# A change to a kernel

A Trainium2 kernel in Tile. Each change is traced through the code before it is run; then its result is given, and at the end why.

## The inputs

From the reference program:

~~~python
D_MODEL = 1024
BATCH = 1
SEQ = 256
DEPTH = 2
RWKV_HEADS = 8
RWKV_HEAD_DIM = 64
RWKV_WIDTH = RWKV_HEADS * RWKV_HEAD_DIM
DECAY_LORA = 64
AAA_LORA = 64
GATE_LORA = 128
RWKV_GN_EPS = 64e-5
RWKV_COLS = 3 * RWKV_WIDTH + DECAY_LORA + AAA_LORA + GATE_LORA
CONF_WIDTH = 256
CONF_CONV_WIDTH = 31
CONF_COLS = 2 * CONF_WIDTH
SHORT_WIDTH = 256
SHORT_CONV_WIDTH = 3
SHORT_COLS = 3 * SHORT_WIDTH
N_BRANCHES = 3
GATE_COLS = N_BRANCHES * D_MODEL
IN_COLS = RWKV_COLS + CONF_COLS + SHORT_COLS + GATE_COLS
D_FF = 2816
N_EXPERTS = 8
TOP_K = 2
EXPERT_FF = 2816
MOE_BLOCK = 256
LN_EPS = 1e-5
kernel_name = "hybrid_rwkv7_conformer_shortconv_moe_deepnorm"
~~~

The reference program's inputs, by name, type and shape:

~~~text
x: float32 [1, 256, 1024]
w_in: float32 [2, 1024, 6144]
rwkv_mu: float32 [2, 1792]
rwkv_w0: float32 [2, 512]
rwkv_w2: float32 [2, 64, 512]
rwkv_a0: float32 [2, 512]
rwkv_a2: float32 [2, 64, 512]
rwkv_g2: float32 [2, 128, 512]
rwkv_k_k: float32 [2, 512]
rwkv_k_a: float32 [2, 512]
rwkv_r_k: float32 [2, 8, 64]
rwkv_ln_g: float32 [2, 512]
rwkv_ln_b: float32 [2, 512]
rwkv_w_o: float32 [2, 512, 1024]
conf_dw: float32 [2, 31, 256]
conf_dw_b: float32 [2, 256]
conf_ln_g: float32 [2, 256]
conf_ln_b: float32 [2, 256]
conf_w_o: float32 [2, 256, 1024]
short_dw: float32 [2, 3, 256]
short_w_o: float32 [2, 256, 1024]
w_out: float32 [2, 1024, 1024]
ln1_g: float32 [2, 1024]
ln1_b: float32 [2, 1024]
ffn_w_gate: float32 [1, 1024, 2816]
ffn_w_up: float32 [1, 1024, 2816]
ffn_w_down: float32 [1, 2816, 1024]
moe_router: float32 [1, 1024, 8]
moe_w_gate: float32 [1, 8, 1024, 2816]
moe_w_up: float32 [1, 8, 1024, 2816]
moe_w_down: float32 [1, 8, 2816, 1024]
ln2_g: float32 [2, 1024]
ln2_b: float32 [2, 1024]
~~~

## The kernel

This version passes the check below. Parts that the changes do not touch are left out, as marked.

~~~python
import math
from contextlib import ExitStack
import numpy as np
import concourse.bass as bass
import concourse.bacc as bacc
import concourse.tile as tile
from concourse import mybir
from concourse.bass_utils import run_bass_kernel_spmd
F32 = mybir.dt.float32
F32R = mybir.dt.float32r
U32 = mybir.dt.uint32
I32 = mybir.dt.int32
AF = mybir.ActivationFunctionType
OP = mybir.AluOpType
AX = mybir.AxisListType
PSUM = bass.MemoryType.PSUM
D = 1024
T = 256
DEPTH = 2
NH = 8
CH = 4
FF = 2816
NE = 8
NJ = FF // 256
ALPHA = (2.0 * DEPTH) ** 0.25
# ... lines 26 to 43 left out
def pack(inp):
# ... lines 45 to 91 left out
    wst = np.stack(units)
# ... lines 93 to 104 left out
    lnp = np.stack([np.stack([f[n + "_g"][l], f[n + "_b"][l]]) for l in range(DEPTH) for n in ("ln1", "ln2")])
    router = f["moe_router"][0].reshape(8, 128, NE).transpose(1, 0, 2)
    arr = {
        "xtok": x.reshape(2, 128, D),
        "xT": x.T.reshape(8, 128, T).transpose(1, 0, 2),
        "wst": wst, "par": par, "lora": lora, "lnp": lnp, "router": router,
    }
    return {k: np.ascontiguousarray(v) for k, v in arr.items()}
class Net:
    A_TAGS = ("a", "Pi", "QR", "XV", "r", "k", "kk", "v", "RH")
    def __init__(self, ctx, tc, A, out, dbg=None, stop=None):
        self.ctx, self.tc, self.nc, self.A, self.out = ctx, tc, tc.nc, A, out
        self.dbg, self.stop = dbg or {}, stop
        nc = tc.nc
        self.unit = 0
        self.cst = ctx.enter_context(tc.tile_pool(name="cst", bufs=1))
        self.act = ctx.enter_context(tc.tile_pool(name="act", bufs=1))
        self.ring = ctx.enter_context(tc.tile_pool(name="ring", bufs=RING))
        self.hl = ctx.enter_context(tc.tile_pool(name="hl", bufs=HL))
        self.psA = ctx.enter_context(tc.tile_pool(name="psA", bufs=3, space=PSUM))
        self.psB = ctx.enter_context(tc.tile_pool(name="psB", bufs=5, space=PSUM))
        self.rings = [(self.ring, RING)]
        self.hls = [(self.hl, HL)]
        self.nhl = 0
    def dump(self, name, ap):
        if name in self.dbg:
            self.nc.sync.dma_start(self.dbg[name], ap)
    def pa(self):
        return self.psA.tile([128, 512], F32, name="pa")
    def pb(self):
        return self.psB.tile([128, 512], F32, name="pb")
    def fetch(self):
        pool = self.pick(self.rings, self.unit)
        raw = pool.tile([128, 2048], F32, name="raw")
        self.nc.sync.dma_start(raw, self.A["wst"][self.unit])
        self.unit += 1
        return raw
# ... lines 142 to 147 left out
    def split(self, src):
        pool = self.pick(self.hls, self.nhl)
        self.nhl += 1
        hi = pool.tile([128, 1024], F32R, name="hi")
        self.nc.scalar.copy(hi, src)
        lo = pool.tile([128, 1024], F32R, name="lo")
        self.nc.vector.tensor_sub(lo, src, hi)
        return hi, lo
    def halves(self):
        raw = self.fetch()
        for h in range(2):
            yield self.split(raw[:, h * 1024:(h + 1) * 1024])
    def mm3(self, out, lh, ll, rh, rl, start, stop):
        mm = self.nc.tensor.matmul
        mm(out, lhsT=lh, rhs=rh, start=start, stop=False)
        mm(out, lhsT=lh, rhs=rl, start=False, stop=False)
        mm(out, lhsT=ll, rhs=rh, start=False, stop=stop)
    def stt(self, out, a, s, b, op0=OP.mult, op1=OP.add):
        self.nc.vector.scalar_tensor_tensor(out, a, s, b, op0=op0, op1=op1)
    def hilo(self, pool, src, shape, name, bufs=None):
        hi = pool.tile(shape, F32R, name=name + "h", bufs=bufs)
        lo = pool.tile(shape, F32R, name=name + "l", bufs=bufs)
        self.nc.scalar.copy(hi, src)
        self.nc.vector.tensor_sub(lo, src, hi)
        return hi, lo
    def constants(self):
        with self.tc.tile_pool(name="tmpc", bufs=1, side="right") as tp:
            self.constants_(tp)
    def constants_(self, tp):
        nc, cst, A = self.nc, self.cst, self.A
        jp = tp.tile([128, 128], I32, name="jp")
        nc.gpsimd.iota(jp, pattern=[[1, 128]], base=0, channel_multiplier=-1)
# ... lines 180 to 186 stand in the diff
        nc.gpsimd.iota(si, pattern=[[0, 1]], base=0, channel_multiplier=1)
        tf = tp.tile([128, 128], F32, name="tf")
        nc.vector.tensor_copy(tf, ti)
        pf = tp.tile([128, 1], F32, name="pf")
        nc.vector.tensor_copy(pf, si)
        half = tp.tile([128, 1], F32, name="half")
        nc.vector.tensor_scalar(half, pf, 64.0, None, op0=OP.is_ge)
        sf = tp.tile([128, 1], F32, name="sf")
        self.stt(sf, half, -64.0, pf)
        mask = cst.tile([128, 128], F32, name="mask")
        self.mask = mask
        nc.vector.tensor_scalar(mask[:, 0:64], tf[:, 0:64], sf, None, op0=OP.is_gt)
        nc.vector.tensor_scalar(mask[:, 64:128], tf[:, 0:64], sf, None, op0=OP.is_ge)
        sb = tp.tile([128, 1], F32, name="sb")
        ci = tp.tile([128, 1], I32, name="ci")
        nc.vector.tensor_single_scalar(ci, si, 4, op=OP.logical_shift_right)
        nc.vector.tensor_single_scalar(ci, ci, 3, op=OP.bitwise_and)
        nc.vector.tensor_copy(sb, ci)
        tb = tp.tile([128, 64], F32, name="tb")
        tbi = tp.tile([128, 64], I32, name="tbi")
        nc.gpsimd.iota(tbi, pattern=[[1, 4], [0, 16]], base=0, channel_multiplier=0)
        nc.vector.tensor_copy(tb, tbi)
        m1 = cst.tile([128, 64], F32, name="m1")
        m2 = cst.tile([128, 64], F32, name="m2")
        s2 = tp.tile([128, 1], F32, name="s2")
        t2 = tp.tile([128, 64], F32, name="t2")
        nc.vector.tensor_scalar(s2, sb, 2.0, None, op0=OP.is_ge)
        nc.vector.tensor_scalar(t2, tb, 2.0, None, op0=OP.is_ge)
        nc.vector.tensor_scalar(m2, t2, s2, None, op0=OP.is_gt)
        nc.vector.tensor_scalar(m1, tb, sb, None, op0=OP.is_gt)
        nc.vector.tensor_sub(m1, m1, m2)
        self.m1, self.m2 = m1, m2
        self.od = cst.tile([128, 1], F32, name="od")
        nc.vector.tensor_single_scalar(ci, si, 1, op=OP.bitwise_and)
        nc.vector.tensor_copy(self.od, ci)
        self.ev = cst.tile([128, 1], F32, name="ev")
        nc.vector.tensor_scalar(self.ev, self.od, -1.0, 1.0, op0=OP.mult, op1=OP.add)
        self.nev = cst.tile([128, 1], F32, name="nev")
        nc.vector.tensor_scalar(self.nev, self.ev, -1.0, None, op0=OP.mult)
        eyei = tp.tile([128, 256], I32, name="eyei")
        nc.gpsimd.iota(eyei, pattern=[[1, 16], [-1, 16]], base=0, channel_multiplier=0)
        self.eye = cst.tile([128, 16, 16], F32, name="eye")
        nc.vector.tensor_scalar(self.eye.rearrange("p a b -> p (a b)"), eyei, 0.0, None, op0=OP.is_equal)
        self.bd = cst.tile([128, 128], F32, name="bd")
# ... lines 231 to 233 left out
        self.bdm = cst.tile([128, 128], F32, name="bdm")
        nc.vector.tensor_scalar(self.bdm, self.bd, 1.0 / 64.0, None, op0=OP.mult)
        self.hs = cst.tile([128, 4, 8], F32, name="hs")
# ... lines 237 to 240 left out
        self.hsm = cst.tile([128, 4, 8], F32, name="hsm")
        nc.vector.tensor_scalar(self.hsm, self.hs, 1.0 / 64.0, None, op0=OP.mult)
        pt = self.pb()
        self.hsT = cst.tile([8, 4, 128], F32, name="hsT")
        for i in range(4):
            nc.tensor.transpose(pt[0:8, i * 128:(i + 1) * 128], self.hs[:, i, :], self.ident)
        nc.scalar.copy(self.hsT.rearrange("p a b -> p (a b)"), pt[0:8, :])
        self.onc = cst.tile([128, 128], F32, name="onc")
        nc.vector.memset(self.onc, 1.0 / 256.0)
        self.rst = cst.tile([128, 256], F32, name="rst")
        nc.vector.memset(self.rst, 1.0)
        nc.vector.memset(self.rst.rearrange("p (c t) -> p c t", t=64)[:, :, 0:1], 0.0)
        self.Sbd = [cst.tile([128, 4, 2, 64], F32, name=f"Sbd{i}") for i in range(2)]
        for t in self.Sbd:
            nc.vector.memset(t, 0.0)
        self.eps = cst.tile([128, 2], F32, name="eps")
        nc.vector.memset(self.eps[:, 0:1], LN_EPS)
# ... lines 258 to 267 left out
    def load_x(self):
        nc, A = self.nc, self.A
        with self.tc.tile_pool(name="xin", bufs=1) as xp:
            xf = xp.tile([128, 8, T], F32, name="xf")
            nc.scalar.dma_start(xf, A["xT"])
            self.xTh = self.act.tile([128, 8, T], F32R, name="xTh")
            self.xTl = self.act.tile([128, 8, T], F32R, name="xTl")
# ... lines 275 to 284 left out
        ps = self.pa()
        for c, hl in enumerate(self.halves()):
            self.proj(ps[:, c * 256:(c + 1) * 256], hl)
        return ps
    def mixer(self, l):
        nc, tc = self.nc, self.tc
        W, WA_ = self.rwb, self.rw
        def t4(name, dt=F32, bufs=None):
            return (WA_ if name in self.A_TAGS else W).tile([128, 4, T], dt, name=name, bufs=bufs)
        lora = self.ring.tile([128, 2048], F32, name="raw")[:, 0:1024]
        nc.sync.dma_start(lora, self.A["lora"][l])
        dst = {"r": t4("r"), "k": t4("k"), "v": t4("v")}
# ... lines 297 to 299 left out
            t = W.tile([128, T], F32, name="sh", bufs=2)
# ... lines 301 to 306 left out
        Pi = t4("Pi")
        g = t4("g")
        def lora_part():
# ... lines 310 to 313 left out
            for i in range(0, 4, 2):
# ... lines 315 to 318 left out
                for j in range(2):
                    nc.scalar.activation(a[:, i + j], ps[:, j * T:(j + 1) * T], AF.Sigmoid,
                                         bias=self.p(l, "a0", i + j))
            for i in range(0, 4, 2):
# ... lines 323 to 326 left out
                for j in range(2):
                    nc.scalar.activation(sig[:, i + j], ps[:, j * T:(j + 1) * T], AF.Sigmoid,
                                         bias=self.p(l, "w0", i + j))
# ... lines 330 to 352 left out
        kk = t4("kk")
# ... lines 354 to 357 left out
        ps = self.pb()
# ... lines 359 to 363 left out
        QR = WA_.tile([128, 4, CH, 2, 64], F32, name="QR")
        BK = [W.tile([128, 4, 2, 64], F32, name="BK", bufs=5) for _ in range(CH)]
# ... lines 366 to 368 left out
            t = W.tile([128, T], F32, name="sh", bufs=2)
# ... lines 370 to 394 left out
        XV = WA_.tile([128, CH, NH, 64], F32, name="XV")
# ... lines 396 to 412 left out
        M = W.tile([128, 2, 2, NH, 128], F32, name="M")
# ... lines 414 to 423 left out
        for c in range(CH):
# ... lines 425 to 427 left out
            BKt.append(W.tile([128, NH, 64], F32, name="BK", bufs=5))
            nc.scalar.copy(BKt[c].rearrange("p h t -> p (h t)"), ps)
        self.dump(f"M{l}", M)
        y = WA_.tile([128, 16, 32], F32, name="kk")
        for q in range(4):
            par = 1 if q < 2 else 0
            src = M[32 * q:32 * q + 32, par].rearrange("p c h t -> p (c h) t")
            src = src[:, :, 32 * (q % 2):32 * (q % 2) + 32].rearrange("p s (b t) -> p t s b", b=2)
# ... lines 436 to 440 left out
        tmp = W.tile([128, 256], F32, name="tmpT")
# ... lines 442 to 446 left out
        TT = WA_.tile([128, 16, 64], F32, name="r")
# ... lines 448 to 450 left out
        for dstT, view in ((TT, "p t s -> p t s"), (TN, "p t s -> p s t")):
            E = WA_.tile([128, 16, 2, 16], F32, name="RH")
            src = Tm if dstT is TT else Tm.rearrange("p t s -> p s t")
# ... lines 454 to 477 left out
        U = W.tile([128, 16, 64], F32, name="tmp", bufs=2)
        for b, ps in enumerate(sysmm(LT[0], TN)):
# ... lines 480 to 486 left out
        U = W.tile([128, 16, 64], F32, name="tmp", bufs=2)
        for b, ps in enumerate(sysmm(LT[1], TN)):
# ... lines 489 to 496 left out
        for c in range(CH):
# ... lines 498 to 517 left out
            if c + 1 < CH:
# ... lines 519 to 524 left out
                pv = ps[:, 0:256].rearrange("p (a t) -> p a t", a=4)
# ... lines 526 to 556 left out
        ps = self.pb()
        for i in range(4):
            nc.tensor.matmul(ps[0:8, 0:T], lhsT=self.hsm[:, i], rhs=sq[:, i], start=i == 0, stop=i == 3)
        rs = W.tile([8, T], F32, name="d2")
# ... lines 561 to 581 left out
        self.xo = []
# ... lines 583 to 586 left out
    def fill(self, l):
        nc, tc = self.nc, self.tc
        self.ybc = self.act.tile([128, 8, T], F32, name="ybc")
        yc = self.act.tile([128, 8, T], F32, name="ga")
        with tc.tile_pool(name="fl", bufs=1) as W:
            u = W.tile([128, 2, T + 30], F32, name="u")
            nc.gpsimd.memset(u[:, :, 0:30], 0.0)
            for i, pair in enumerate(PROJ_B):
                ps = self.proj2()
                sg = W.tile([128, T], F32, name="sg", bufs=2)
# ... lines 597 to 601 left out
            for i, pair in enumerate(PROJ_C):
                ps = self.proj2()
                if i < 2:
                    sg = W.tile([128, T], F32, name="sg", bufs=2)
# ... lines 606 to 612 left out
            for n in range(8):
                ps = self.proj2()
                nc.scalar.activation(self.ybc[:, n], ps[:, 0:T], AF.Sigmoid)
                nc.scalar.activation(yc[:, n], ps[:, T:2 * T], AF.Sigmoid)
            self.ysh, self.ysl = self.hilo(W, sy, [128, 2, T], "ys")
            cv = W.tile([128, 2, T], F32, name="cv")
            for i in range(2):
                nc.vector.tensor_scalar(cv[:, i], u[:, i, 0:T], self.p(l, "dw", 31 * i), self.p(l, "dw_b", i),
                                        op0=OP.mult, op1=OP.add)
                for j in range(1, 31):
                    self.stt(cv[:, i], u[:, i, j:j + T], self.p(l, "dw", 31 * i + j), cv[:, i])
            ps = self.pa()
# ... lines 625 to 630 left out
            ps = self.pa()
            for i in range(2):
                nc.tensor.matmul(ps[:, 0:T], lhsT=self.onc, rhs=sq[:, i], start=i == 0, stop=i == 1)
            rs = W.tile([128, T], F32, name="sg", bufs=2)
            nc.scalar.activation(rs, ps[:, 0:T], AF.Sqrt, bias=self.eps[:, 0:1])
            nc.vector.reciprocal(rs, rs)
            for i in range(2):
                nc.vector.tensor_mul(cv[:, i], cv[:, i], rs)
                nc.vector.tensor_scalar(cv[:, i], cv[:, i], self.p(l, "cln_g", i), self.p(l, "cln_b", i),
                                        op0=OP.mult, op1=OP.add)
            nc.scalar.activation(sq, cv, AF.Sigmoid)
            nc.vector.tensor_mul(cv, cv, sq)
            self.dump(f"cv{l}", cv)
            self.ych, self.ycl = self.hilo(W, cv, [128, 2, T], "ys")
            for o, yh, yl in ((yc, self.ysh, self.ysl), (self.ybc, self.ych, self.ycl)):
                for hn, (hi, lo) in enumerate(self.halves()):
                    for n in range(0, 4, 2):
                        ps = self.pa()
                        for j in range(2):
                            for k in range(2):
                                s = slice(((n + j) * 2 + k) * 128, ((n + j) * 2 + k + 1) * 128)
                                self.mm3(ps[:, j * T:(j + 1) * T], hi[:, s], lo[:, s], yh[:, k], yl[:, k], k == 0, k == 1)
                        r = o[:, 4 * hn + n:4 * hn + n + 2].rearrange("p a t -> p (a t)")
                        nc.vector.tensor_mul(r, r, ps)
                        if o is self.ybc:
                            r2 = yc[:, 4 * hn + n:4 * hn + n + 2].rearrange("p a t -> p (a t)")
                            nc.vector.tensor_add(r, r, r2)
        self.ga = self.act.tile([128, 8, T], F32, name="ga")
        for n in range(4):
            ps = self.proj2()
            nc.scalar.activation(self.ga[:, 2 * n:2 * n + 2].rearrange("p a t -> p (a t)"), ps, AF.Sigmoid)
    def merge(self, l):
        nc = self.nc
        mh = self.rw.tile([128, 8, T], F32R, name="QR")
        ml = self.rw.tile([128, 8, T], F32R, name="XV")
        for g in range(2):
            raw = self.fetch()
            for hn in range(2):
                hi, lo = self.split(raw[:, hn * 1024:(hn + 1) * 1024])
                n = 4 * g + 2 * hn
                ps = self.pa()
                for j in range(2):
                    for k in range(4):
                        s = slice((j * 4 + k) * 128, (j * 4 + k + 1) * 128)
                        self.mm3(ps[:, j * T:(j + 1) * T], hi[:, s], lo[:, s], self.yah[:, k], self.yal[:, k],
                                 k == 0, k == 3)
                s = slice(n, n + 2)
                t = self.rw.tile([128, 2, T], F32, name="RH")
                nc.vector.tensor_mul(t, ps.rearrange("p (a t) -> p a t", a=2), self.ga[:, s])
                nc.vector.tensor_add(t, t, self.ybc[:, s])
                nc.scalar.copy(mh[:, s], t)
                nc.vector.tensor_sub(ml[:, s], t, mh[:, s])
        self.acc = [self.pb() for _ in range(4)]
        hl = []
        for u in range(4):
# ... lines 686 to 726 stand in the diff
                k = 4 * g + j
# ... lines 728 to 743 stand in the diff
            hl2 = W.tile([128, 2, T], F32R, name="hl2", bufs=3)
            for f in range(2):
                ps = self.proj2()
                sg = W.tile([128, T], F32, name="fs", bufs=2)
                nc.scalar.activation(sg, ps[:, 0:T], AF.Silu)
                nc.vector.tensor_mul(sg, sg, ps[:, T:2 * T])
                nc.scalar.copy(hh[:, f], sg)
                nc.vector.tensor_sub(hl2[:, f], sg, hh[:, f])
            todo.append((j, hh, hl2, list(self.halves())))
            if self.acc is None:
                self.acc = [self.pb() for _ in range(4)]
            if 1 <= j < NJ - 1:
# ... lines 756 to 846 stand in the diff
            for m in range(2):
                nc.tensor.transpose(ps[:, m * 128:(m + 1) * 128], oh[:, m, i * 128:(i + 1) * 128], self.identr)
            nc.scalar.copy(oht[:, i], ps[:, 0:T])
# ... lines 850 to 888 stand in the diff
                for u in range(2):
                    raw = self.fetch()
                    for h in range(2):
                        hi, lo = self.split(raw[:, h * 1024:(h + 1) * 1024])
                        for kk in range(2):
                            k = 4 * u + 2 * h + kk
                            s = slice(kk * 512, (kk + 1) * 512)
                            self.mm3(ps, got[0][e % 2][:, k], got[1][e % 2][:, k], hi[:, s], lo[:, s], k == 0, k == 7)
                sg = W.tile([128, 256], F32, name="fs", bufs=2)
# ... lines 898 to 904 stand in the diff
                    nc.tensor.transpose(pt[:, f * 128:(f + 1) * 128], sg[:, f * 128:(f + 1) * 128], self.ident)
                hh = W.tile([128, 2, 128], F32R, name="hh", bufs=2)
                hl2 = W.tile([128, 2, 128], F32R, name="hl2", bufs=2)
                pv = pt[:, 0:256].rearrange("p (a t) -> p a t", a=2)
                nc.scalar.copy(hh, pv)
# ... lines 910 to 986 stand in the diff
        self.load_x()
# ... lines 988 to 993 stand in the diff
                self.mixer(l)
            with tc.tile_pool(name=f"ring{l}", bufs=RING2, reuse_waits="tile") as R, \
# ... lines 996 to 1034 stand in the diff
    A, feed = {}, {}
    for k, v in arrays.items():
        feed[f"in_{k}"] = v
        A[k] = nc.dram_tensor(f"in_{k}", v.shape, mybir.dt.from_np(v.dtype), kind="ExternalInput").ap()
    out = nc.dram_tensor("out_0_dram", (2, 128, D), F32, kind="ExternalOutput").ap()
    with tile.TileContext(nc) as tc:
        with ExitStack() as ctx:
            Net(ctx, tc, A, out).run()
    r = run_bass_kernel_spmd(nc, [feed], core_ids=[0])
    return r.results[0]["out_0_dram"].reshape(1, T, D)
~~~

## The check

Each version is built for the chip and then run in the instruction-level simulator with its race detector on. The run must end, and the outputs must be finite and agree with the reference within bounds. A version can fail by a data race, a semaphore race, a deadlock, NaN or inf, wrong values, a read of memory that it has not written, or a refusal by the build. The simulator fills memory that was never written with NaN and refuses most reads of bytes that still belong to an earlier tile. Tile gives a tile its slot at its first write; tiles of one tag take their slots in the order in which the code first writes them, while other ready work may be reordered; a deadlock over slots is found when the kernel is built. The race detector takes semaphore waits and drains, with what follows from them, as order. Queue order serves between TensorE's matmuls and transposes, except in the row-tile case below; on another engine it does not order a compute instruction's write after an earlier compute instruction's read, whatever the distance. It also counts as data races, when nothing orders them, two engines on one PSUM bank and 32-partition quadrant, reads included; two matmuls from different row tiles of one tiling mode into one bank and quadrant; and two Pool instructions in which different Q7 cores both read or both write the same 16 partitions, the cores being counted from each operand's start partition. A wait on an engine's compute instruction covers its earlier compute instructions. Most reads of SBUF or PSUM bytes last written under another tensor's name are refused, padding included.

## Change 1, to the kernel above

~~~diff
--- before.py
+++ after.py
@@ -180,7 +180,7 @@
         self.ident = cst.tile([128, 128], F32, name="ident")
         nc.vector.tensor_scalar(self.ident, jp, 0.0, None, op0=OP.is_equal)
         self.upper = cst.tile([128, 128], F32, name="upper")
-        nc.vector.tensor_scalar(self.upper, jp, 0.0, None, op0=OP.is_gt)
+        nc.vector.tensor_scalar(self.upper, jp, 0.0, None, op0=OP.is_ge)
         ti = tp.tile([128, 128], I32, name="ti")
         nc.gpsimd.iota(ti, pattern=[[0, 2], [1, 64]], base=0, channel_multiplier=0)
         si = tp.tile([128, 1], I32, name="si")
@@ -686,41 +686,50 @@
             hl += list(self.halves())
             for k in (2 * u, 2 * u + 1):
                 self.out_mm(mh[:, k, 0:128], ml[:, k, 0:128], hl[k], 0, k, 7)
-        for k in range(8):
-            self.out_mm(mh[:, k, 128:256], ml[:, k, 128:256], hl[k], 1, k, 7)
-    def out_mm(self, lh, ll, hl, m, k, last):
         for n in range(2):
+            for k in range(8):
+                self.out_mm(mh[:, k, 128:256], ml[:, k, 128:256], hl[k], 1, k, 7, (n,))
+    def out_mm(self, lh, ll, hl, m, k, last, ns=(0, 1)):
+        for n in ns:
             s = slice(n * 512, (n + 1) * 512)
             self.mm3(self.acc[2 * m + n], lh, ll, hl[0][:, s], hl[1][:, s], k == 0, k == last)
     def ln_rows(self, idx, pool, names=("lnG", "lnB")):
         G = pool.tile([128, D], F32, name=names[0])
         B = pool.tile([128, D], F32, name=names[1])
-        for t, j in ((G, 0), (B, 1)):
-            row = self.A["lnp"][idx, j]
-            self.nc.gpsimd.dma_start(t, bass.AP(tensor=row.tensor, offset=row.offset, ap=[[0, 128], [1, D]]))
+        self.row_load(G, idx, 0)
+        self.row_load(B, idx, 1)
         return G, B
-    def norm(self, m, src, G, B, pool):
-        nc = self.nc
+    def row_load(self, t, idx, j):
+        row = self.A["lnp"][idx, j]
+        self.nc.gpsimd.dma_start(t, bass.AP(tensor=row.tensor, offset=row.offset, ap=[[0, 128], [1, D]]))
+    def norm(self, m, src, G, B):
+        nc, cst = self.nc, self.cst
         x = self.xt[m]
+        st = cst.tile([128, 2, 6], F32, name="st", bufs=2)
         for n in range(2):
             s = slice(n * 512, (n + 1) * 512)
-            self.stt(x[:, s], self.xo[m][:, s], ALPHA, src[n])
-        st = pool.tile([128, 2, 6], F32, name="st", bufs=2)
+            if src is not None:
+                self.stt(x[:, s], self.xo[m][:, s], ALPHA, src[n])
+            nc.vector.bn_stats(st[:, n], x[:, s])
+        mv = cst.tile([128, 2], F32, name="mv", bufs=2)
+        nc.vector.bn_aggr(mv, st)
+        rs = cst.tile([128, 1], F32, name="rs", bufs=2)
+        nc.scalar.activation(rs, mv[:, 1:2], AF.Sqrt, bias=self.eps[:, 0:1])
         for n in range(2):
-            nc.vector.bn_stats(st[:, n], x[:, n * 512:(n + 1) * 512])
-        mv = pool.tile([128, 2], F32, name="mv", bufs=2)
-        nc.vector.bn_aggr(mv, st)
-        rs = pool.tile([128, 1], F32, name="rs", bufs=2)
-        nc.scalar.activation(rs, mv[:, 1:2], AF.Sqrt, bias=self.eps[:, 0:1])
+            s = slice(n * 512, (n + 1) * 512)
+            self.stt(x[:, s], x[:, s], mv[:, 0:1], G[:, s], OP.subtract, OP.mult)
         nc.vector.reciprocal(rs, rs)
-        nc.vector.tensor_scalar(x, x, mv[:, 0:1], rs, op0=OP.subtract, op1=OP.mult)
-        nc.vector.tensor_mul(x, x, G)
-        nc.vector.tensor_add(x, x, B)
-    def to_T(self, m):
+        for n in range(2):
+            s = slice(n * 512, (n + 1) * 512)
+            self.stt(x[:, s], x[:, s], rs, B[:, s])
+    def to_T(self, m, dst=None):
         nc = self.nc
-        if m == 0:
-            self.xTh = self.act.tile([128, 8, T], F32R, name="xTh")
-            self.xTl = self.act.tile([128, 8, T], F32R, name="xTl")
+        if dst is None:
+            if m == 0:
+                self.xTh = self.act.tile([128, 8, T], F32R, name="xTh")
+                self.xTl = self.act.tile([128, 8, T], F32R, name="xTl")
+            c = slice(m * 128, (m + 1) * 128)
+            dst = self.xTh[:, :, c], self.xTl[:, :, c]
         for g in range(2):
             ps = self.pa()
             for j in range(4):
@@ -728,16 +737,15 @@
                 nc.tensor.transpose(ps[:, j * 128:(j + 1) * 128], self.xt[m][:, k * 128:(k + 1) * 128], self.ident)
             pv = ps.rearrange("p (a t) -> p a t", a=4)
             s = slice(4 * g, 4 * g + 4)
-            c = slice(m * 128, (m + 1) * 128)
-            nc.scalar.copy(self.xTh[:, s, c], pv)
-            nc.vector.tensor_sub(self.xTl[:, s, c], pv, self.xTh[:, s, c])
+            nc.scalar.copy(dst[0][:, s], pv)
+            nc.vector.tensor_sub(dst[1][:, s], pv, dst[0][:, s])
     def ffn(self, l, W):
         nc = self.nc
         self.acc = None
-        def down(m, j, hh, hl2, wd):
+        def down(m, j, hh, hl2, wd, ns=(0, 1)):
             for f in range(2):
                 s = slice(m * 128, (m + 1) * 128)
-                self.out_mm(hh[:, f, s], hl2[:, f, s], wd[f], m, 2 * j + f, 2 * NJ - 1)
+                self.out_mm(hh[:, f, s], hl2[:, f, s], wd[f], m, 2 * j + f, 2 * NJ - 1, ns)
         todo = []
         for j in range(NJ):
             hh = W.tile([128, 2, T], F32R, name="hh", bufs=3)
@@ -756,91 +764,102 @@
                 for m in range(2):
                     down(m, *todo[0])
                 todo.pop(0)
-        for m in range(2):
+        for t in todo:
+            down(0, *t)
+        for n in range(2):
             for t in todo:
-                down(m, *t)
-    def router(self, W):
-        nc = self.nc
-        tf = W.tile([128, 8, NE], F32, name="rt")
+                down(1, *t, (n,))
+    def route_consts(self):
+        nc, C = self.nc, self.cst
+        tf = C.tile([128, 8, NE], F32, name="rt")
         nc.gpsimd.dma_start(tf, self.A["router"])
-        rh, rl = self.hilo(W, tf, [128, 8, NE], "rt")
-        io8i = W.tile([128, NE], I32, name="io8i")
-        nc.gpsimd.iota(io8i, pattern=[[1, NE]], base=0, channel_multiplier=0)
-        io8 = W.tile([128, NE], F32, name="io8")
-        nc.vector.tensor_copy(io8, io8i)
-        sel = W.tile([128, 2, NE], F32, name="sel")
-        wt = self.wt = W.tile([128, 2, NE], F32, name="wt")
-        for m in range(2):
-            c = slice(m * 128, (m + 1) * 128)
-            ps = self.pa()
-            for k in range(8):
-                self.mm3(ps[:, 0:NE], self.xTh[:, k, c], self.xTl[:, k, c], rh[:, k], rl[:, k], k == 0, k == 7)
-            lg = W.tile([128, NE], F32, name="lg", bufs=2)
-            nc.vector.tensor_copy(lg, ps[:, 0:NE])
-            top = W.tile([128, 8], F32, name="top", bufs=2)
-            nc.vector.max(top, lg)
-            idx = W.tile([128, 8], U32, name="idx", bufs=2)
-            nc.vector.max_index(idx, top, lg)
-            xf = W.tile([128, 2], F32, name="idxf", bufs=2)
-            nc.vector.tensor_copy(xf, idx[:, 0:2])
-            ex = W.tile([128, 4], F32, name="ex", bufs=2)
-            nc.vector.tensor_scalar(ex[:, 0:2], top[:, 0:2], top[:, 0:1], None, op0=OP.subtract)
-            nc.scalar.activation(ex[:, 0:2], ex[:, 0:2], AF.Exp)
-            nc.vector.tensor_add(ex[:, 2:3], ex[:, 0:1], ex[:, 1:2])
-            nc.vector.reciprocal(ex[:, 2:3], ex[:, 2:3])
-            nc.vector.tensor_scalar(ex[:, 0:2], ex[:, 0:2], ex[:, 2:3], None, op0=OP.mult)
-            oh = W.tile([128, 2, NE], F32, name="oh", bufs=2)
-            for j in range(2):
-                nc.vector.tensor_scalar(oh[:, j], io8, xf[:, j:j + 1], None, op0=OP.is_equal)
-            nc.vector.tensor_add(sel[:, m], oh[:, 0], oh[:, 1])
-            nc.vector.tensor_scalar(wt[:, m], oh[:, 0], ex[:, 0:1], None, op0=OP.mult)
-            self.stt(wt[:, m], oh[:, 1], ex[:, 1:2], wt[:, m])
-        ones = W.tile([128, 128], F32, name="ones")
-        nc.vector.memset(ones, 1.0)
-        pos = self.pos = W.tile([128, 2, NE], F32, name="pos")
-        for m in range(2):
-            ps = self.pa()
-            if m:
-                nc.tensor.matmul(ps[:, 0:NE], lhsT=ones, rhs=sel[:, 0], start=True, stop=False)
-            nc.tensor.matmul(ps[:, 0:NE], lhsT=self.upper, rhs=sel[:, m], start=m == 0, stop=True)
-            nc.vector.tensor_scalar(pos[:, m], ps[:, 0:NE], 1.0, None, op0=OP.add)
-        nc.vector.tensor_mul(pos, pos, sel)
-        nc.vector.tensor_scalar(pos, pos, -1.0, None, op0=OP.add)
+        self.rt = C.tile([128, 8, 2, NE], F32R, name="rthl")
+        nc.scalar.copy(self.rt[:, :, 0], tf)
+        nc.vector.tensor_sub(self.rt[:, :, 1], tf, self.rt[:, :, 0])
+        it = C.tile([128, 128], I32, name="it")
+        nc.gpsimd.iota(it, pattern=[[1, 128]], base=0, channel_multiplier=0)
+        self.io8 = C.tile([128, NE], F32, name="io8")
+        nc.vector.tensor_copy(self.io8, it[:, 0:NE])
+        self.slot = C.tile([128, 128], F32, name="slot")
+        nc.vector.tensor_scalar(self.slot, it, 1.0, None, op0=OP.add)
+        self.ones = C.tile([128, 128], F32, name="ones")
+        nc.vector.memset(self.ones, 1.0)
+        self.identr = C.tile([128, 128], F32R, name="identr")
+        nc.vector.tensor_copy(self.identr, self.ident)
+        self.sel = C.tile([128, 2, NE], F32, name="sel")
+        self.pos = C.tile([128, 2, NE], F32, name="pos")
+        self.wt = C.tile([128, 2, NE], F32, name="wt")
+        self.top = C.tile([128, 2, 8], F32, name="top")
+        self.oh8 = C.tile([128, 2, 2, NE], F32, name="oh8")
+        self.lg = C.tile([128, 2, NE], F32, name="lg")
+        self.xkh = self.xkl = None
+    def route(self, m, xh, xl):
+        nc, C = self.nc, self.cst
+        ps = self.pa()
+        for k in range(8):
+            r = self.rt[:, k].rearrange("p a e -> p (a e)")
+            nc.tensor.matmul(ps[:, 0:2 * NE], lhsT=xh[:, k], rhs=r, start=k == 0, stop=False)
+            nc.tensor.matmul(ps[:, 0:2 * NE], lhsT=xl[:, k], rhs=r, start=False, stop=k == 7)
+        nc.vector.tensor_reduce(self.lg[:, m], ps[:, 0:2 * NE].rearrange("p (a e) -> p e a", a=2), axis=AX.X, op=OP.add)
+        nc.vector.max(self.top[:, m], self.lg[:, m])
+        idx = C.tile([128, 8], U32, name="idx", bufs=2)
+        nc.vector.max_index(idx, self.top[:, m], self.lg[:, m])
+        xf = C.tile([128, 2], F32, name="idxf", bufs=2)
+        nc.vector.tensor_copy(xf, idx[:, 0:2])
+        for j in range(2):
+            nc.vector.tensor_scalar(self.oh8[:, m, j], self.io8, xf[:, j:j + 1], None, op0=OP.is_equal)
+        nc.vector.tensor_add(self.sel[:, m], self.oh8[:, m, 0], self.oh8[:, m, 1])
+        ps = self.pa()
+        if m:
+            nc.tensor.matmul(ps[:, 0:NE], lhsT=self.ones, rhs=self.sel[:, 0], start=True, stop=False)
+        nc.tensor.matmul(ps[:, 0:NE], lhsT=self.upper, rhs=self.sel[:, m], start=m == 0, stop=True)
+        nc.vector.tensor_mul(self.pos[:, m], ps[:, 0:NE], self.sel[:, m])
+    def weights(self):
+        nc, C = self.nc, self.cst
         ps = self.pa()
         for m in range(2):
-            nc.tensor.matmul(ps[:, 0:NE], lhsT=ones, rhs=sel[:, m], start=m == 0, stop=m == 1)
-        most = W.tile([128, 1], F32, name="most")
+            nc.tensor.matmul(ps[:, 0:NE], lhsT=self.ones, rhs=self.sel[:, m], start=m == 0, stop=m == 1)
+        most = C.tile([128, 1], F32, name="most")
         nc.vector.tensor_reduce(most, ps[:, 0:NE], axis=AX.X, op=OP.max)
-        self.most = W.tile([128, 1], I32, name="mosti")
+        self.most = C.tile([128, 1], I32, name="mosti")
         nc.vector.tensor_copy(self.most, most)
-        slot = self.slot = W.tile([128, 128], F32, name="slot")
-        sli = W.tile([128, 128], I32, name="sli")
-        nc.gpsimd.iota(sli, pattern=[[1, 128]], base=0, channel_multiplier=0)
-        nc.vector.tensor_copy(slot, sli)
-        self.identr = W.tile([128, 128], F32R, name="identr")
-        nc.vector.tensor_copy(self.identr, self.ident)
-        self.dump("pos", pos)
-        self.dump("wt", wt)
+        ex = C.tile([128, 2, 2], F32, name="ex")
+        for m in range(2):
+            nc.vector.tensor_scalar(ex[:, m], self.top[:, m, 0:2], self.top[:, m, 0:1], None, op0=OP.subtract)
+        nc.scalar.activation(ex, ex, AF.Exp)
+        den = C.tile([128, 2], F32, name="den")
+        nc.vector.tensor_add(den, ex[:, :, 0], ex[:, :, 1])
+        nc.vector.reciprocal(den, den)
+        for m in range(2):
+            nc.vector.tensor_scalar(ex[:, m], ex[:, m], den[:, m:m + 1], None, op0=OP.mult)
+            nc.vector.tensor_scalar(self.wt[:, m], self.oh8[:, m, 0], ex[:, m, 0:1], None, op0=OP.mult)
+            self.stt(self.wt[:, m], self.oh8[:, m, 1], ex[:, m, 1:2], self.wt[:, m])
+        self.dump("pos", self.pos)
+        self.dump("wt", self.wt)
     def gather(self, es, W):
         nc = self.nc
         n = len(es)
         oh = W.tile([128, 2, n * 128], F32R, name="ohm", bufs=2)
-        for i, e in enumerate(es):
-            for m in range(2):
+        for m in range(2):
+            for i, e in enumerate(es):
                 nc.vector.tensor_scalar(oh[:, m, i * 128:(i + 1) * 128], self.slot, self.pos[:, m, e:e + 1], None,
                                         op0=OP.is_equal)
         xeh = [W.tile([128, 8, 128], F32R, name="xeh", bufs=3) for _ in es]
         xel = [W.tile([128, 8, 128], F32R, name="xel", bufs=3) for _ in es]
-        for k in range(8):
+        for kp in range(4):
             ps = self.pa()
-            for m in range(2):
+            for kk in range(2):
+                k = 2 * kp + kk
                 s = slice(k * 128, (k + 1) * 128)
-                nc.tensor.matmul(ps[:, 0:n * 128], lhsT=self.xkh[:, m, s], rhs=oh[:, m], start=m == 0, stop=False)
-                nc.tensor.matmul(ps[:, 0:n * 128], lhsT=self.xkl[:, m, s], rhs=oh[:, m], start=False, stop=m == 1)
+                o = ps[:, kk * 256:kk * 256 + n * 128]
+                for m in range(2):
+                    nc.tensor.matmul(o, lhsT=self.xkh[:, m, s], rhs=oh[:, m], start=m == 0, stop=False)
+                    nc.tensor.matmul(o, lhsT=self.xkl[:, m, s], rhs=oh[:, m], start=False, stop=m == 1)
+            pv = ps.rearrange("p (k i t) -> p k i t", k=2, t=128)
             for i in range(n):
-                r = ps[:, i * 128:(i + 1) * 128]
-                nc.scalar.copy(xeh[i][:, k], r)
-                nc.vector.tensor_sub(xel[i][:, k], r, xeh[i][:, k])
+                q = slice(2 * kp, 2 * kp + 2)
+                nc.scalar.copy(xeh[i][:, q], pv[:, :, i])
+                nc.vector.tensor_sub(xel[i][:, q], pv[:, :, i], xeh[i][:, q])
         oht = W.tile([128, n, T], F32R, name="oht", bufs=2)
         for i in range(n):
             ps = self.psA.tile([128, 512], F32R, name="pa")
@@ -850,39 +869,38 @@
         return xeh, xel, oht
     def moe(self, W):
         nc = self.nc
-        self.xkh = self.act.tile([128, 2, D], F32R, name="xTh")
-        self.xkl = self.act.tile([128, 2, D], F32R, name="xTl")
-        for m in range(2):
-            nc.scalar.copy(self.xkh[:, m], self.xt[m])
-            nc.vector.tensor_sub(self.xkl[:, m], self.xt[m], self.xkh[:, m])
-        acc = self.act.tile([128, 2, D], F32, name="ybc")
-        nc.gpsimd.memset(acc, 0.0)
-        self.macc = acc
+        acc = self.macc
         got = None
         pend = None
-        def down(j, hh, hl2, wd, Y):
+        def down(j, hh, hl2, wd, Y, ns=(0, 1)):
             for f in range(2):
-                for n in range(2):
+                for n in ns:
                     s = slice(n * 512, (n + 1) * 512)
                     self.mm3(Y[n], hh[:, f], hl2[:, f], wd[f][0][:, s], wd[f][1][:, s], j == 0 and f == 0,
                              j == NJ - 1 and f == 1)
-        def scatter(e, Y, oht):
-            yh = W.tile([128, D], F32R, name="yh", bufs=1)
-            yl = W.tile([128, D], F32R, name="yl", bufs=1)
-            for n in range(2):
+        def scatter(e, Y, oht, ns=(0, 1)):
+            for n in ns:
                 s = slice(n * 512, (n + 1) * 512)
-                nc.scalar.copy(yh[:, s], Y[n])
-                nc.vector.tensor_sub(yl[:, s], Y[n], yh[:, s])
-            for m in range(2):
-                for n in range(2):
-                    s = slice(n * 512, (n + 1) * 512)
+                yh = W.tile([128, 512], F32R, name="yh", bufs=2)
+                yl = W.tile([128, 512], F32R, name="yl", bufs=2)
+                nc.scalar.copy(yh, Y[n])
+                nc.vector.tensor_sub(yl, Y[n], yh)
+                for m in range(2):
                     ps = self.pb()
-                    nc.tensor.matmul(ps, lhsT=oht[:, m * 128:(m + 1) * 128], rhs=yh[:, s], start=True, stop=False)
-                    nc.tensor.matmul(ps, lhsT=oht[:, m * 128:(m + 1) * 128], rhs=yl[:, s], start=False, stop=True)
+                    nc.tensor.matmul(ps, lhsT=oht[:, m * 128:(m + 1) * 128], rhs=yh, start=True, stop=False)
+                    nc.tensor.matmul(ps, lhsT=oht[:, m * 128:(m + 1) * 128], rhs=yl, start=False, stop=True)
                     self.stt(acc[:, m, s], ps, self.wt[:, m, e:e + 1], acc[:, m, s])
         for e in range(NE):
+            if e == NE // 2:
+                pend()
+                pend = None
+                self.spill(W)
             if e % 2 == 0:
                 got = self.gather((e, e + 1), W)
+            if e == 0:
+                self.weights()
+                for m in range(2):
+                    nc.scalar.mul(acc[:, m], self.xt[m], ALPHA)
             Y = None
             for j in range(NJ):
                 ps = self.pa()
@@ -898,7 +916,8 @@
                 nc.scalar.activation(sg, ps[:, 0:256], AF.Silu)
                 nc.vector.tensor_mul(sg, sg, ps[:, 256:512])
                 wd = list(self.halves())
-                if pend is not None:
+                last = e == NE - 1 and j == NJ - 1
+                if pend is not None and not last:
                     pend()
                 pt = self.pb()
                 for f in range(2):
@@ -910,77 +929,74 @@
                 nc.vector.tensor_sub(hl2, pv, hh)
                 if Y is None:
                     Y = [self.pb(), self.pb()]
-                def pend(j=j, hh=hh, hl2=hl2, wd=wd, Y=Y, e=e, oht=got[2][:, e % 2]):
-                    down(j, hh, hl2, wd, Y)
+                before = pend
+                def pend(ns=(0, 1), j=j, hh=hh, hl2=hl2, wd=wd, Y=Y, e=e, oht=got[2][:, e % 2]):
+                    down(j, hh, hl2, wd, Y, ns)
                     if j == NJ - 1:
-                        scatter(e, Y, oht)
-        pend()
-    def spill(self):
-        nc, tc = self.nc, self.tc
+                        scatter(e, Y, oht, ns)
+        for n in range(2):
+            before((n,))
+            pend((n,))
+    def spill(self, W):
+        nc, tc, K = self.nc, self.tc, self.cst
         most = nc.values_load(self.most[0:1, 0:1], min_val=0, max_val=T)
-        base = self.unit - 3 * NJ * NE
+        base = self.unit - 3 * NJ * (NE // 2)
         wst = self.A["wst"]
+        pos = K.tile([128, 2, NE], F32, name="spos")
+        wt = K.tile([128, 2, NE], F32, name="swt")
+        tmp = K.tile([128, 2, NE - 1], F32, name="rot")
+        oh = W.tile([128, 2, 128], F32R, name="ohm", bufs=2)
+        xe = W.tile([128, 8, 128], F32, name="xeh", bufs=3)
+        oht = W.tile([128, T], F32, name="oht", bufs=2)
+        ya = W.tile([128, D], F32, name="xel", bufs=3)
+        raw = [W.tile([128, D], F32, name=n, bufs=3) for n in ("xeh", "xeh", "xel", "xel")]
+        sg = W.tile([128, 256], F32, name="fs", bufs=2)
+        h = W.tile([128, 2, 128], F32, name="hh", bufs=2)
+        ps, pt = self.pa(), self.pb()
+        pr = self.psA.tile([128, 512], F32R, name="pa")
         with tc.If(most > 128):
-            with tc.tile_pool(name="sp", bufs=1) as W:
-                pos = W.tile([128, 2, NE], F32, name="pos")
-                wt = W.tile([128, 2, NE], F32, name="wt")
-                nc.vector.tensor_scalar(pos, self.pos, -128.0, None, op0=OP.add)
-                nc.vector.tensor_copy(wt, self.wt)
-                with tc.For_i(0, NE, 1) as e:
-                    oh = W.tile([128, 2, 128], F32, name="oh")
-                    xe = W.tile([128, 8, 128], F32, name="xe")
-                    oht = W.tile([128, T], F32, name="oht")
-                    ya = W.tile([128, D], F32, name="ya")
-                    nc.vector.memset(ya, 0.0)
+            nc.vector.tensor_scalar(pos, self.pos, -128.0, None, op0=OP.add)
+            nc.vector.tensor_copy(wt, self.wt)
+            with tc.For_i(0, NE, 1) as e:
+                nc.vector.memset(ya, 0.0)
+                for m in range(2):
+                    nc.vector.tensor_scalar(oh[:, m], self.slot, pos[:, m, 0:1], None, op0=OP.is_equal)
+                for k in range(8):
                     for m in range(2):
-                        nc.vector.tensor_scalar(oh[:, m], self.slot, pos[:, m, 0:1], None, op0=OP.is_equal)
-                    for k in range(8):
-                        ps = self.pa()
-                        for m in range(2):
-                            nc.tensor.matmul(ps[:, 0:128], lhsT=self.xo[m][:, k * 128:(k + 1) * 128], rhs=oh[:, m],
-                                             start=m == 0, stop=m == 1)
-                        nc.scalar.copy(xe[:, k], ps[:, 0:128])
-                    ps = self.pa()
-                    for m in range(2):
-                        nc.tensor.transpose(ps[:, m * 128:(m + 1) * 128], oh[:, m], self.ident)
-                    nc.scalar.copy(oht, ps[:, 0:T])
-                    for j in range(NJ):
-                        ps = self.pa()
-                        raw = []
-                        for u in range(3):
-                            r = W.tile([128, 2048], F32, name="sraw", bufs=3)
-                            src = wst[bass.ds(e * (3 * NJ) + (base + 3 * j + u), 1)]
-                            nc.sync.dma_start(r, src.rearrange("a p c -> p (a c)"))
-                            raw.append(r)
-                        for k in range(8):
-                            u, kk = divmod(k, 4)
-                            nc.tensor.matmul(ps, lhsT=xe[:, k], rhs=raw[u][:, kk * 512:(kk + 1) * 512],
-                                             start=k == 0, stop=k == 7)
-                        sg = W.tile([128, 256], F32, name="sfs")
-                        nc.scalar.activation(sg, ps[:, 0:256], AF.Silu)
-                        nc.vector.tensor_mul(sg, sg, ps[:, 256:512])
-                        pt = self.pb()
+                        s = slice(k * 128, (k + 1) * 128)
+                        nc.tensor.matmul(ps[:, 0:128], lhsT=self.xkh[:, m, s], rhs=oh[:, m], start=m == 0, stop=False)
+                        nc.tensor.matmul(ps[:, 0:128], lhsT=self.xkl[:, m, s], rhs=oh[:, m], start=False, stop=m == 1)
+                    nc.scalar.copy(xe[:, k], ps[:, 0:128])
+                for m in range(2):
+                    nc.tensor.transpose(pr[:, m * 128:(m + 1) * 128], oh[:, m], self.identr)
+                nc.scalar.copy(oht, pr[:, 0:T])
+                for j in range(NJ):
+                    for u in range(6):
+                        src = wst[bass.ds(e * (3 * NJ) + (base + 3 * j + u // 2), 1)]
+                        w = raw[u % 4]
+                        nc.sync.dma_start(w, src[:, :, u % 2 * D:(u % 2 + 1) * D].rearrange("a p c -> p (a c)"))
+                        if u < 4:
+                            for kk in range(2):
+                                nc.tensor.matmul(ps, lhsT=xe[:, 2 * u + kk], rhs=w[:, kk * 512:(kk + 1) * 512],
+                                                 start=u + kk == 0, stop=u + kk == 4)
+                    nc.scalar.activation(sg, ps[:, 0:256], AF.Silu)
+                    nc.vector.tensor_mul(sg, sg, ps[:, 256:512])
+                    for f in range(2):
+                        nc.tensor.transpose(pt[:, f * 128:(f + 1) * 128], sg[:, f * 128:(f + 1) * 128], self.ident)
+                    nc.scalar.copy(h.rearrange("p f t -> p (f t)"), pt[:, 0:256])
+                    for n in range(2):
                         for f in range(2):
-                            nc.tensor.transpose(pt[:, f * 128:(f + 1) * 128], sg[:, f * 128:(f + 1) * 128], self.ident)
-                        h = W.tile([128, 2, 128], F32, name="sh")
-                        nc.scalar.copy(h.rearrange("p f t -> p (f t)"), pt[:, 0:256])
-                        for n in range(2):
-                            pt = self.pb()
-                            for f in range(2):
-                                nc.tensor.matmul(pt, lhsT=h[:, f],
-                                                 rhs=raw[2][:, f * 1024 + n * 512:f * 1024 + (n + 1) * 512],
-                                                 start=f == 0, stop=f == 1)
-                            nc.vector.tensor_add(ya[:, n * 512:(n + 1) * 512], pt, ya[:, n * 512:(n + 1) * 512])
-                    for m in range(2):
-                        for n in range(2):
-                            s = slice(n * 512, (n + 1) * 512)
-                            ps = self.pb()
-                            nc.tensor.matmul(ps, lhsT=oht[:, m * 128:(m + 1) * 128], rhs=ya[:, s], start=True, stop=True)
-                            self.stt(self.macc[:, m, s], ps, wt[:, m, 0:1], self.macc[:, m, s])
-                    for t in (pos, wt):
-                        tmp = W.tile([128, 2, NE - 1], F32, name="rot")
-                        nc.vector.tensor_copy(tmp, t[:, :, 1:NE])
-                        nc.vector.tensor_copy(t[:, :, 0:NE - 1], tmp)
+                            nc.tensor.matmul(pt, lhsT=h[:, f], rhs=raw[f][:, n * 512:(n + 1) * 512],
+                                             start=f == 0, stop=f == 1)
+                        nc.vector.tensor_add(ya[:, n * 512:(n + 1) * 512], pt, ya[:, n * 512:(n + 1) * 512])
+                for m in range(2):
+                    for n in range(2):
+                        s = slice(n * 512, (n + 1) * 512)
+                        nc.tensor.matmul(pt, lhsT=oht[:, m * 128:(m + 1) * 128], rhs=ya[:, s], start=True, stop=True)
+                        self.stt(self.macc[:, m, s], pt, wt[:, m, 0:1], self.macc[:, m, s])
+                for t in (pos, wt):
+                    nc.vector.tensor_copy(tmp, t[:, :, 1:NE])
+                    nc.vector.tensor_copy(t[:, :, 0:NE - 1], tmp)
     def run(self):
         nc, tc = self.nc, self.tc
         self.constants()
@@ -988,6 +1004,7 @@
         dram = self.ctx.enter_context(tc.tile_pool(name="dram", bufs=1, space=bass.MemoryType.DRAM))
         self.xsave = dram.tile([2, 128, D], F32, name="xsave")
         for l in range(DEPTH):
+            moe = l % 2
             rw = ExitStack()
             self.rw = W = rw.enter_context(tc.tile_pool(name=f"rw{l}", bufs=1, side="right", reuse_waits="tile"))
             with tc.tile_pool(name=f"rwb{l}", bufs=1, reuse_waits="tile") as self.rwb:
@@ -996,39 +1013,52 @@
                     tc.tile_pool(name=f"hl{l}", bufs=HL2, reuse_waits="tile") as H:
                 self.rings.append((R, RING2))
                 self.hls.append((H, HL2))
+                if moe:
+                    self.route_consts()
                 self.merge(l)
                 G, B = self.ln_rows(2 * l, W, ("kk", "v"))
                 x = self.act.tile([128, 2, D], F32, name="ga")
                 self.xt = [x[:, m] for m in range(2)]
+                if moe:
+                    self.macc = self.act.tile([128, 2, D], F32, name="ybc")
+                    kh, kl = [self.act.tile([128, 2, D], F32R, name=n) for n in ("xTh", "xTl")]
                 for m in range(2):
-                    self.norm(m, [self.acc[2 * m], self.acc[2 * m + 1]], G, B, W)
-                    self.to_T(m)
+                    self.norm(m, [self.acc[2 * m], self.acc[2 * m + 1]], G, B)
+                    if not moe:
+                        self.to_T(m)
+                    else:
+                        xT = [W.tile([128, 8, 128], F32R, name=n) for n in (("a", "Pi"), ("r", "k"))[m]]
+                        self.to_T(m, xT)
+                        nc.scalar.copy(kh[:, m], self.xt[m])
+                        nc.vector.tensor_sub(kl[:, m], self.xt[m], kh[:, m])
+                        self.route(m, *xT)
                 self.dump(f"x1{l}0", self.xt[0])
                 rw.close()
                 self.xo = self.xt
-                K = self.ctx.enter_context(tc.tile_pool(name="keep", bufs=1, side="right", reuse_waits="tile")) if l % 2 else None
                 with tc.tile_pool(name=f"ffn{l}", bufs=1, side="right", reuse_waits="tile") as W:
-                    if l % 2 == 0:
+                    if not moe:
+                        G, B = self.ln_rows(2 * l + 1, W)
                         self.ffn(l, W)
                         src = [[self.acc[2 * m], self.acc[2 * m + 1]] for m in range(2)]
+                        for m in range(2):
+                            self.norm(m, src[m], G, B)
+                            self.to_T(m)
+                            nc.gpsimd.dma_start(self.xsave[m], self.xt[m])
                     else:
-                        self.router(K)
+                        self.xkh, self.xkl = kh, kl
                         self.moe(W)
-                        src = [[self.macc[:, m, 0:512], self.macc[:, m, 512:1024]] for m in range(2)]
+                        gb = self.act.tile([128, 2, D], F32, name="ga")
+                        self.row_load(gb[:, 0], 2 * l + 1, 0)
+                        self.row_load(gb[:, 1], 2 * l + 1, 1)
+                        self.xt = [self.macc[:, m] for m in range(2)]
+                        for m in range(2):
+                            self.norm(m, None, gb[:, 0], gb[:, 1])
+                            for n, q in enumerate((nc.sync, nc.scalar)):
+                                s = slice(n * 512, (n + 1) * 512)
+                                q.dma_start(self.out[m][:, s], self.xt[m][:, s])
+                    self.dump(f"x2{l}0", self.xt[0])
                 self.rings.pop()
                 self.hls.pop()
-            if l % 2:
-                self.spill()
-            with tc.tile_pool(name=f"ln{l}", bufs=1, side="right", reuse_waits="tile") as W:
-                G, B = self.ln_rows(2 * l + 1, W)
-                for m in range(2):
-                    self.norm(m, src[m], G, B, W)
-                    if l + 1 < DEPTH:
-                        self.to_T(m)
-                        nc.gpsimd.dma_start(self.xsave[m], self.xt[m])
-                    else:
-                        nc.sync.dma_start(self.out[m], self.xt[m])
-                self.dump(f"x2{l}0", self.xt[0])
 def kernel(**inputs):
     arrays = pack(inputs)
     nc = bacc.Bacc("TRN2", target_bir_lowering=False, num_devices=1)
~~~

### Trace

1. Inventory, in diff order.
- constants_: `upper` compares with `is_ge`.
- merge/out_mm: the m=1 half runs n-major, through `ns`.
- ln_rows/row_load: split into two functions, same DMAs.
- norm: `st`, `mv`, `rs` move to `cst`; the scale is re-associated; `src` may be None.
- to_T: optional `dst`.
- ffn: tail reordered.
- router: becomes `route_consts`, `route(m)` and `weights`, with tiles in `cst`.
- gather: two k per PSUM bank.
- moe: `macc` seeded with ALPHA·x, `yh`/`yl` per half, spill called at e=4, last two downs n-major.
- spill: tiles on the tags of pool W plus `cst`, raw in half units, one PSUM tile per role.
- run: layer-1 routing inside the norm loop on rw tags a/Pi/r/k; norms move inside the ring scope; "keep" and "ln" pools removed.

2. Slot numbering. `jp` has `[[1,128]]` and channel_multiplier −1, so jp[p,j]=j−p. With `is_ge`, column j sums sel over p≤j, an inclusive count. Is every token then off by one? `pos = ps * sel` gives 1-based ranks and 0 for an unselected token. `slot` is `it + 1.0`, hence 1..128, so rank 1 meets slot 1 and 0 meets nothing. For m=1 the `ones` matmul adds all of sel[:,0]. Spill subtracts 128: rank 129 becomes 1, and unselected gives −128. The three edits agree. No other printed line uses `upper`.

3. out_mm order. Merge m=1: n=0 runs k=0..7 into acc[2] with start at k=0 and stop at k=7, then n=1 into acc[3]. These are separate `pb` banks, so no zero region is shared. In ffn, j=1..9 pops 0..8 and leaves todo=[9,10]. `down(1, *t, (n,))` binds ns after wd. The last k is 2·10+1=21=2·NJ−1, so every group closes.

4. norm. (x−mean)·G is followed by ·rs+B, which is LayerNorm. `stt` has at most one PSUM operand, `src[n]`. `reciprocal(rs)` follows the Sqrt and precedes its use, and Tile orders ACT to DVE. With src None, x is `macc`, already holding ALPHA·x plus the expert sum. ALPHA is applied once: `nc.scalar.mul(acc[:, m], self.xt[m], ALPHA)` on that path and the `stt` on the other.

5. Routing operands. `self.rt[:, k]` flattens to 16 contiguous columns, hi then lo. xh and xl against both give columns 0–7 and 8–15, and the reduce over "p e a" adds them, so all four products are in the logit. `lg[:, m]` has 8 values for `max`. The second `pa` holds a single accumulation group. `sel[:,0]` exists before route(1) reads it. Exp runs later in `weights`, from `top`, which both routes have written.

6. Tags of rw. xT for m=0 takes a/Pi, for m=1 r/k; each is 8·128·4=4096 B, equal to t4. G/B hold kk/v and merge holds QR/XV/RH. Could `xo` sit in a/Pi, making the first xT wait for xo[1], which norm(1) reads later? The tags of `xo`, `yah` and `yal` are on lines left out. If xo is on r/k, the m=1 tiles come after norm(1), xo's last reader; if yah/yal are on a/Pi, they died in merge. The choice of pairs fits that, but this stays unproved.

7. act tags. `kh`/`kl` take xTh/xTl after the last projection of fill. The new `macc` on "ybc" is first written at e=0, after merge's reads of the old one. `gb` on "ga" is written after moe, and x on "ga" was last read by the `scalar.mul`. The final norm reads only macc and gb. No earlier owner is read again.

8. gather. For kp=0, kk=0 fills columns 0–255 with start..stop, then kk=1 starts in the same bank. Does the second start damage the first? The Trainium skill's PSUM page says a first_mm matmul clears bits, not data, and group 0 already has its last matmul, so its sums stay. `pv[:, :, i]` is [128,2,128] and matches `xeh[i][:, q]`. All 512 columns are written, since n=2.

9. moe schedule. e=0: gather, then weights, then the seed; the first scatter comes at e=1, j=0, so wt and macc exist. e=4: pend (e=3, j=10) runs with its scatter, pend becomes None, spill, gather(4,5). At e=7, j=10 the `not last` test skips pend, so `before` is j=9 and pend is j=10, both with the same Y. n=0: down 9, down 10, scatter half 0; then n=1. `hh` needs two live tiles and has bufs=2. Split tiles were already all written before pend on an ordinary trip, so HL demand does not rise. psB holds Y0, Y1, pt and two scatter tiles: five.

10. spill slots. xe plus two raw is 3 of "xeh"; ya plus two raw is 3 of "xel". Are the slots of experts 2 and 3 free? Their last readers are the up matmuls of e≤3, before spill, and gather(4,5) writes after it. "ohm" and "oht" have two slots, and expert 3's `oht` is consumed by the earlier pend(). psA serves ps and pr, psB serves pt. No cycle appears. The tiles are requested outside the If and first written within it; the passing code already first wrote psA/psB tiles in that loop, though pool W's are new there.

11. spill arithmetic. At e=4, 4·33=132 units are fetched; `base = self.unit - 3*NJ*(NE//2)` removes 132, the first expert unit. u=0..3 reads halves of units 0 and 1 into raw[0..3], k=2u+kk; start only at (0,0), stop only at (3,1). u=4,5 overwrite raw[0], raw[1] after their matmuls (Tile orders the reuse), and raw[f] is the f half of the down unit. `ya` is zeroed each trip. Operand pairs are F32R with F32R (xkh/oh, oh/identr) or F32 with F32. Nothing written only inside the If is read outside it.

12. Space. cst grows: norm tiles 256, rt 256, rthl 512, it/slot/ones/identr 2048, small tiles about 900; roughly 4 KB, live also in the mixer. RING, HL and the mixer's tiles are partly left out, so the total cannot be formed. ffn0 gains 8 KB for G/B (14 to 22 KB), below ffn1: ohm 4, xeh 12, xel 12, oht 4, fs 2, hh 2, hl2 2, yh 4, yl 4 = 46 KB.

13. Weighing. The printed arithmetic, flags and slots close. The riskiest new access is the spill on all three xeh/xel slots, closed by `pend()` before `self.spill(W)` and gather after it. Remaining doubts are xo's tags (deadlock) and 4 KB in the mixer (build). The forecast is a pass.

Verdict before the run: it passes the check (chance of passing: 75 in 100).

### Result

The version passed the check.

## Why change 1 passed

A near version deadlocked:

~~~text
DeadlockException: Deadlock detected!
Tile raw_12169 (needed by I-12170, InstDMACopy from kernel.py::139) is waiting for a slot of tag 'raw' (without tag= or offset=, a tile's tag is its name) of pool 'ring1' (bufs=2); all of that tag's slots are held by raw_12037, raw_12062.
Tile oht_11495 (needed by I-11476, BassTileConditionalBlock from kernel.py::943) is waiting for a slot of tag 'oht' (without tag= or offset=, a tile's tag is its name) of pool 'ffn1' (bufs=2); all of that tag's slots are held by oht_11453, oht_9637.
If the tiles on a line above must be live at the same time, raise bufs= for their tag or give some of them another tag.
[cut]
~~~

From that version to this one (the hunks that bear on the fault; 2 others are left out):

~~~diff
--- before.py
+++ after.py
@@ -892,4 +892,8 @@
                     self.stt(acc[:, m, s], ps, self.wt[:, m, e:e + 1], acc[:, m, s])
         for e in range(NE):
+            if e == NE // 2:
+                pend()
+                pend = None
+                self.spill(W)
             if e % 2 == 0:
                 got = self.gather((e, e + 1), W)
@@ -898,6 +902,4 @@
                 for m in range(2):
                     nc.scalar.mul(acc[:, m], self.xt[m], ALPHA)
-            if e == NE // 2:
-                self.spill(W)
             Y = None
             for j in range(NJ):
@@ -941,19 +943,24 @@
         base = self.unit - 3 * NJ * (NE // 2)
         wst = self.A["wst"]
+        pos = K.tile([128, 2, NE], F32, name="spos")
+        wt = K.tile([128, 2, NE], F32, name="swt")
+        tmp = K.tile([128, 2, NE - 1], F32, name="rot")
+        oh = W.tile([128, 2, 128], F32R, name="ohm", bufs=2)
+        xe = W.tile([128, 8, 128], F32, name="xeh", bufs=3)
+        oht = W.tile([128, T], F32, name="oht", bufs=2)
+        ya = W.tile([128, D], F32, name="xel", bufs=3)
+        raw = [W.tile([128, D], F32, name=n, bufs=3) for n in ("xeh", "xeh", "xel", "xel")]
+        sg = W.tile([128, 256], F32, name="fs", bufs=2)
+        h = W.tile([128, 2, 128], F32, name="hh", bufs=2)
+        ps, pt = self.pa(), self.pb()
+        pr = self.psA.tile([128, 512], F32R, name="pa")
         with tc.If(most > 128):
-            pos = K.tile([128, 2, NE], F32, name="spos")
-            wt = K.tile([128, 2, NE], F32, name="swt")
             nc.vector.tensor_scalar(pos, self.pos, -128.0, None, op0=OP.add)
             nc.vector.tensor_copy(wt, self.wt)
             with tc.For_i(0, NE, 1) as e:
-                oh = W.tile([128, 2, 128], F32R, name="ohm", bufs=2)
-                xe = W.tile([128, 8, 128], F32, name="xeh", bufs=3)
-                oht = W.tile([128, T], F32, name="oht", bufs=2)
-                ya = W.tile([128, D], F32, name="xel", bufs=3)
                 nc.vector.memset(ya, 0.0)
                 for m in range(2):
                     nc.vector.tensor_scalar(oh[:, m], self.slot, pos[:, m, 0:1], None, op0=OP.is_equal)
                 for k in range(8):
-                    ps = self.pa()
                     for m in range(2):
                         s = slice(k * 128, (k + 1) * 128)
~~~

The riskiest place is the slot count around spill. Tag `oht` has `bufs=2`, and one gather tile serves two experts. The tile of gather(2,3) stays live until expert 3's j=10 `pend` runs `scatter`. In this version `pend()`, `pend = None` and `self.spill(W)` stand before `got = self.gather((e, e + 1), W)`, so that tile's last reader is already written and spill's `oht` gets a slot.

The near version called spill after gather(4,5) and flushed no `pend`. Spill's `oht` was then a third live tile. The message says so: `oht_11495`, needed by the `BassTileConditionalBlock` I-11476, waits while `oht_11453` and `oht_9637` hold both slots. Likely these are gather(4,5) and gather(2,3). The last readers of both were written after the block, which Tile schedules as one unit, and they first write `pb` tiles, a tag that the block uses too, so they had to follow it and neither could be released.

The `raw` line is likely a consequence. It names pool `ring1` and `InstDMACopy`, as in `fetch`; the lines of the near version's own staging in spill are not printed.

The same order lets spill fill `xeh` and `xel`: `xe` plus two `raw` tiles makes three, and `ya` plus two makes three. The deciding rule, a fixed number of slots per tag, is stated by the message.

On a chip. No chip run of this version is shown, and a pass in the simulator leaves that open.

The trace in hindsight. The forecast was right. Step 10 decided it, with "expert 3's `oht` is consumed by the earlier pend()", resting on step 9's order of pend, spill, gather(4,5). No step's conclusion is false, but step 13 wrongly credits `pend()` with the `xeh`/`xel` slots: `pend` reads neither tag, and those slots rest on the up matmuls written before spill and on gather(4,5) coming after it, as step 10 says; what `pend()` frees is `oht`. Recounted: 132 units at 33 per expert, a 46 KB total for the ffn1 tags listed, and about 4 KB of `cst` growth agree with the code. Step 6's view of the tags of `xo`, `yah` and `yal` rested on left-out lines, and step 12 could not form the total. The pass settles both doubts for the build: no slot cycle, and the pools fit. Whether the `most > 128` branch ran is not shown.

To carry over. When a conditional block takes tiles from tags the surrounding loop also uses, count per tag the tiles first written before the block whose last readers are written after it and must follow it, deferred closures included, and where there are any, compare that count plus the block's own tiles with `bufs`.
